# A change to a kernel

A Trainium2 kernel in Tile. Each change is traced through the code before it is run; then its result is given, and at the end why.

## The inputs

From the reference program:

~~~python
D_MODEL = 1024
BATCH = 1
SEQ = 256
DEPTH = 2
CHUNK = 64
Q_BLOCK = 128
D_MIX = D_MODEL
LRU_WIDTH = D_MIX // 2
LRU_BLOCKS = 8
LRU_BLOCK_W = LRU_WIDTH // LRU_BLOCKS
CONV_W = 4
RG_C = 8.0
ATTN_WIDTH = D_MIX - LRU_WIDTH
DIFF_HEADS = 4
DIFF_VDIM = ATTN_WIDTH // DIFF_HEADS
DIFF_DH = DIFF_VDIM // 2
ROPE_THETA = 10000.0
D_IN = 2 * LRU_WIDTH + 3 * ATTN_WIDTH
D_FF = 3 * D_MODEL
N_EXPERTS = 8
TOP_K = 2
N_DENSE = (DEPTH + 1) // 2
N_MOE = DEPTH // 2
EPS = 1e-6
MAX_OFFSET_CHUNKS = 64
kernel_name = 'hybrid_rglru_diffattn_moe_adaln'
~~~

The reference program's inputs, by name, type and shape:

~~~text
x: float32 [1, 256, 1024]
c: float32 [1, 1024]
positions: int32 [1, 256]
ada_w: float32 [2, 1024, 6144]
ada_b: float32 [2, 6144]
ln1_g: float32 [2, 1024]
ln2_g: float32 [2, 1024]
w_in: float32 [2, 1024, 2560]
conv_w: float32 [2, 4, 512]
conv_b: float32 [2, 512]
gate_a_w: float32 [2, 8, 64, 64]
gate_a_b: float32 [2, 512]
gate_x_w: float32 [2, 8, 64, 64]
gate_x_b: float32 [2, 512]
lru_lambda: float32 [2, 512]
lam_q1: float32 [2, 64]
lam_k1: float32 [2, 64]
lam_q2: float32 [2, 64]
lam_k2: float32 [2, 64]
subln_g: float32 [2, 128]
w_out: float32 [2, 1024, 1024]
ffn_w_gate: float32 [1, 1024, 3072]
ffn_w_up: float32 [1, 1024, 3072]
ffn_w_down: float32 [1, 3072, 1024]
moe_router: float32 [1, 1024, 8]
moe_w_gate: float32 [1, 8, 1024, 3072]
moe_w_up: float32 [1, 8, 1024, 3072]
moe_w_down: float32 [1, 8, 3072, 1024]
final_g: float32 [1024]
~~~

## The kernel

This version passes the check below. Parts that the changes do not touch are left out, as marked.

~~~python
import math
from contextlib import ExitStack
import numpy as np
import concourse.bass as bass
import concourse.tile as tile
from concourse import mybir
F32 = mybir.dt.float32
F32R = mybir.dt.float32r
I32 = mybir.dt.int32
U32 = mybir.dt.uint32
AF = mybir.ActivationFunctionType
ALU = mybir.AluOpType
AX = mybir.AxisListType
PSUM = bass.MemoryType.PSUM
P = 128
D = 1024
S = 256
NT = S // P
NK = D // P
L = 2
H = 4
NE = 8
# ... lines 23 to 28 left out
MORE_RAW = 1
# ... lines 30 to 34 left out
Q_LN1, Q_LN2, Q_CW, Q_CB, Q_BA, Q_BX, Q_LAM, Q_SUB, Q_N = 0, 8, 16, 32, 36, 40, 44, 48, 49
class Kernel:
    def __init__(self, ctx, tc, a):
        self.ctx, self.tc, self.nc, self.a = ctx, tc, tc.nc, a
        ctx.enter_context(tc.manual_schedule())
        self.const = ctx.enter_context(tc.tile_pool(name="const", bufs=1))
        self.rawp = ctx.enter_context(tc.tile_pool(name="rawp", bufs=RAW_BUFS))
        self.whp = ctx.enter_context(tc.tile_pool(name="whp", bufs=SPLIT_BUFS))
        self.wlp = ctx.enter_context(tc.tile_pool(name="wlp", bufs=SPLIT_BUFS))
        self.small = ctx.enter_context(tc.tile_pool(name="small", bufs=2))
        self.more = None
        self.turn = 0
# ... lines 47 to 52 stand in the diff
    def raw_chunk(self, ap):
        pool = self.rawp
        if self.more is not None:
            self.turn = (self.turn + 1) % (RAW_BUFS + MORE_RAW)
            if self.turn < MORE_RAW:
                pool = self.more
        t = pool.tile([P, 4096], F32, tag="raw", name="raw")
        self.nc.sync.dma_start(t, ap)
        return t
    def split_next(self):
# ... lines 63 to 67 left out
        raw = self.stream[c][1][:, h:h + PIECE]
        wh = self.whp.tile([P, PIECE], F32R, tag="wh", name="wh")
        wl = self.wlp.tile([P, PIECE], F32R, tag="wl", name="wl")
        nc.scalar.activation(wh, raw, AF.Copy)
        nc.vector.tensor_tensor(wl, raw, wh.bitcast(F32), op=ALU.subtract)
        for q in range(0, PIECE, 1024):
            self.ready.append((wh[:, q:q + 1024], wl[:, q:q + 1024]))
# ... lines 75 to 81 stand in the diff
            mm(out, lhsT=wh, rhs=xh, start=start, stop=False)
            mm(out, lhsT=wh, rhs=xl, start=False, stop=False)
            mm(out, lhsT=wl, rhs=xh, start=False, stop=stop)
        else:
            mm(out, lhsT=xh, rhs=wh, start=start, stop=False)
            mm(out, lhsT=xh, rhs=wl, start=False, stop=False)
            mm(out, lhsT=xl, rhs=wh, start=False, stop=stop)
    def setup(self, tmp):
        nc, a, const = self.nc, self.a, self.const
        cst = const.tile([P, C_N], F32, name="cst")
        par = const.tile([P, L, Q_N], F32, name="par")
        ccol = const.tile([P, NK], F32, name="ccol")
        self.x = const.tile([P, NT, D], F32, name="x")
        pos = tmp.tile([P, S + NT], I32, name="pos")
# ... lines 96 to 104 left out
        self.ident = cst[:, C_ID:C_ID + P]
# ... lines 106 to 110 left out
        self.par = par
        self.ones = const.tile([P, P], F32, name="ones")
        nc.gpsimd.memset(self.ones, 1.0)
        sc = const.tile([P, NK], F32, name="sc")
# ... lines 115 to 122 left out
        self.sincos = self.pre.tile([P, 2, S], F32, name="sincos")
# ... lines 124 to 151 left out
        nc.vector.tensor_reduce(dots, pr, axis=AX.X, op=ALU.add)
# ... lines 153 to 161 left out
        nc.scalar.activation(u, ab, AF.Exp, scale=-1.0)
# ... lines 163 to 169 left out
        acc = tmp.tile([P, L, 4], F32, tag="spacc", name="spacc")
# ... lines 171 to 174 left out
        nc.vector.tensor_tensor(acc, acc, z, op=ALU.mult)
        nc.vector.tensor_scalar(sp, lamr, -1.0, 0.0, op0=ALU.mult, op1=ALU.max)
        nc.vector.tensor_tensor(sp, sp, acc, op=ALU.add)
# ... lines 178 to 181 left out
        self.subg = const.tile([P, L], F32, name="subg")
        for l in range(L):
            nc.vector.tensor_scalar(self.subg[:, l:l + 1], par[:, l, Q_SUB:Q_SUB + 1], 1.0 - LINIT[l], None,
                                    op0=ALU.mult)
    def load_layer(self, l):
        nc = self.nc
        self.gw = self.pre.tile([P, 8, P], F32, tag="gw", name="gw")
        nc.scalar.dma_start(self.gw, self.a["gw"][l])
        self.rows = []
        for g in range(3):
            row = self.pre.tile([P, 512], F32, tag=f"row{g}", name=f"row{g}")
            nc.gpsimd.memset(row, 0.0)
            nc.scalar.dma_start(row[0:P:32], self.a["adab"][l, :, g])
# ... lines 195 to 201 stand in the diff
                k = 2 * i + kk
                for j in range(4):
                    nc.tensor.matmul(ps[32 * j:32 * j + 32, :], lhsT=self.csil[:, k, :],
                                     rhs=raw[:, kk, j * 512:(j + 1) * 512], start=(k == 0), stop=(k == NK - 1))
                yield
        nc.vector.tensor_tensor(row, ps, row, op=ALU.add)
        yield
    def mod_cols(self, row, w, name):
        nc = self.nc
        cp = self.psum.tile([P, 4, 4], F32, tag="tr", name="colps")
        for q in range(4):
            nc.tensor.matmul(cp[:, q, :], lhsT=row[:, q * P:(q + 1) * P], rhs=self.sel, start=True, stop=True)
        cols = self.small.tile([P, 2, 4], F32, tag=name, name=name, bufs=1)
        nc.vector.tensor_copy(cols, cp[:, :, 2 * w:2 * w + 2].rearrange("p q j -> p j q"))
        return cols.rearrange("p j q -> p (j q)")
    def mod_rows(self, pool, row, w, name):
# ... lines 218 to 224 stand in the diff
    def rsqrt(self, ss, n, cnt, name):
        nc = self.nc
        v = self.small.tile([P, cnt], F32, tag=name + "v", name=name + "v")
        nc.vector.tensor_scalar(v, ss, 1.0 / n, EPS, op0=ALU.mult, op1=ALU.add)
        k = self.small.tile([P, cnt], I32, tag=name + "k", name=name + "k")
        nc.vector.tensor_scalar(k, v.bitcast(I32), 1, None, op0=ALU.arith_shift_right)
# ... lines 231 to 237 stand in the diff
        return y
    def rstd(self, wide):
        nc = self.nc
        ss = self.small.tile([P, NT], F32, tag="ss", name="ss")
        for t in range(NT):
            nc.scalar.activation(wide("junk"), self.x[:, t, :], AF.Square, accum_out=ss[:, t:t + 1])
        return self.rsqrt(ss, D, NT, "rn")
    def normed(self, wide):
        nc = self.nc
        r = self.rstd(wide)
        xn = [wide("xn") for _ in range(NT)]
        for t in range(NT):
            nc.vector.tensor_scalar(xn[t], self.x[:, t, :], r[:, t:t + 1], None, op0=ALU.mult)
        return xn
    def wide(self, name):
        return self.pre.tile([P, D], F32, tag="xn", name=name, bufs=2)
# ... lines 254 to 260 stand in the diff
                                        self.ident)
            hf = pool.tile([P, 2, S], F32, tag=tag, name="hf", bufs=2)
# ... lines 263 to 274 stand in the diff
        if act:
            nc.scalar.activation(hi, src, AF.Copy)
        else:
            nc.vector.tensor_copy(hi, src)
        nc.vector.tensor_tensor(lo, src, hi.bitcast(F32), op=ALU.subtract)
    def gain(self, lng, sc, name):
# ... lines 281 to 297 stand in the diff
            for t in range(len(ps)):
                ts = slice(t * P, (t + 1) * P)
                for kk in range(2):
                    k = 2 * g + kk
                    self.mm3(ps[t], xh[:, k, ts], xl[:, k, ts], wh[:, kk, :], wl[:, kk, :], k == 0, k == NK - 1)
    def rows_of(self, ps, xh, xl, first, last):
        for b in range(4):
            wh, wl = self.quarter(2)
            for t in range(len(ps)):
                ts = slice(t * P, (t + 1) * P)
# ... lines 308 to 392 stand in the diff
        mx = self.small.tile([P, 2, 2], F32, tag="mx", name="mx")
        nc.vector.tensor_reduce(mx, s, axis=AX.X, op=ALU.max, negate=True)
        sm = self.small.tile([P, 2, 2], F32, tag="sums", name="sums")
        for c in range(2):
            for g in range(2):
                nc.scalar.activation(s[:, c, g, :], s[:, c, g, :], AF.Exp, bias=mx[:, c, g:g + 1],
                                     accum_out=sm[:, c, g:g + 1])
        rc = self.small.tile([P, 2, 2], F32, tag="rc", name="rc")
# ... lines 401 to 447 stand in the diff
            for n in range(2):
                ns = slice(n * 512, (n + 1) * 512)
# ... lines 450 to 480 stand in the diff
    def want_glu(self, g, u, d):
        order = []
        for i in range(NU + 1):
            if i < NU:
                order += [g[i], u[i]]
            if i > 0:
                order.append(d[i - 1])
        for ap in order:
            self.want(ap)
    def layer_mix(self, l, fill):
        nc = self.nc
        def run(n):
# ... lines 493 to 550 stand in the diff
                                     start=(b + i == 0), stop=(b + i == NK - 1))
        gate = self.const.tile([P, NT, NE], F32, tag="gates", name="gates")
        mem = self.const.tile([P, NT, NE], F32, tag="member", name="member")
        for t in range(NT):
            lg = small.tile([P, NE], F32, tag="lg", name="lg")
            nc.vector.tensor_copy(lg, lps[t])
            top = small.tile([P, 8], F32, tag="top", name="top")
            idx = small.tile([P, 8], U32, tag="idx", name="idx")
            nc.vector.max(top, lg)
            nc.vector.max_index(idx, top, lg)
            idf = small.tile([P, 2], F32, tag="idf", name="idf")
            nc.vector.tensor_copy(idf, idx[:, 0:2])
            e = small.tile([P, 2], F32, tag="tope", name="tope")
            nc.vector.tensor_scalar(e, top[:, 0:2], top[:, 0:1], None, op0=ALU.subtract)
# ... lines 565 to 576 left out
        rk = self.psum.tile([P, NT + 1, NE], F32, tag="tr", name="rk")
# ... lines 578 to 582 left out
        rank = self.const.tile([P, NT, NE], F32, tag="rank", name="rank")
        nc.vector.scalar_tensor_tensor(rank, rk[:, 0:NT, :], 1.0, mem, op0=ALU.add, op1=ALU.mult)
        nc.vector.tensor_scalar(rank, rank, 1.0, None, op0=ALU.subtract)
# ... lines 586 to 599 left out
    def gather_pair(self, e0, rank, xh, xl):
        nc, work = self.nc, self.work
        pl = work.tile([P, NT, 2 * P], F32R, tag="pl", name="pl", bufs=2)
        for j in range(2):
            self.place(rank, e0 + j, 0, pl, slice(j * P, (j + 1) * P))
        pts = []
        outs = []
        for j in range(2):
            tp = self.psum.tile([P, NT, P], F32, tag="tr", name="plT")
            for t in range(NT):
                nc.tensor.transpose(tp[:, t, :], pl[:, t, j * P:(j + 1) * P].bitcast(F32), self.ident)
            pt = work.tile([P, NT, P], F32R, tag="pt", name="pt", bufs=4)
            nc.scalar.activation(pt, tp, AF.Copy)
            pts.append(pt)
            outs.append((work.tile([P, NK, P], F32R, tag="eh", name="eh", bufs=3),
                         work.tile([P, NK, P], F32R, tag="el", name="el", bufs=3)))
        self.pairs.append((outs, pts))
        for b in range(0, NK, 2):
            ps = self.psum.tile([P, 2, 2 * P], F32, tag="sc", name="gaps")
            for i in range(2):
                bs = slice((b + i) * P, (b + i + 1) * P)
                for n, (src, t) in enumerate(((xh, 0), (xl, 0), (xh, 1), (xl, 1))):
                    nc.tensor.matmul(ps[:, i, :], lhsT=src[:, t, bs], rhs=pl[:, t, :], start=(n == 0),
                                     stop=(n == 3))
            ef = work.tile([P, 2, 2 * P], F32, tag="ef", name="ef", bufs=2)
            for i in range(2):
                nc.scalar.activation(ef[:, i, :], ps[:, i, :], AF.Identity,
                                     scale=self.gain2[:, b + i:b + i + 1], bias=self.shift2[:, b + i:b + i + 1])
            for j in range(2):
                self.cut(outs[j][0][:, b:b + 2, :], outs[j][1][:, b:b + 2, :], ef[:, :, j * P:(j + 1) * P])
            yield
    def scatter(self, e, y, pt, gate):
        nc, work = self.nc, self.work
        parts = []
        for n in range(2):
            ns = slice(n * 512, (n + 1) * 512)
            yf = work.tile([P, 512], F32, tag="yf", name="yf")
            nc.vector.tensor_tensor(yf, y[n], self.g2[:, ns], op=ALU.mult)
            yh = work.tile([P, 512], F32R, tag="yh", name="yh", bufs=2)
# ... lines 639 to 645 stand in the diff
            for t in range(NT):
# ... lines 647 to 655 stand in the diff
        xl = self.moe.tile([P, NT, D], F32R, tag="xl", name="xl")
        self.work = self.moe
        xn = self.normed(lambda name: self.moe.tile([P, D], F32, tag="eh", name=name, bufs=3))
        for t in range(NT):
            self.cut(xh[:, t, :], xl[:, t, :], xn[t], act=True)
        rank, gate = self.route(xn)
# ... lines 662 to 693 stand in the diff
        n = nc.values_load(self.most[0:1, 0:1])
        with tc.If(n > P):
            for e in range(NE):
                self.stream_plain(e, rank, gate, xh, xl)
    def stream_plain(self, e, rank, gate, xh, xl):
        nc, work, a = self.nc, self.work, self.a
        pl = work.tile([P, NT, 2 * P], F32R, tag="pl", name="pl2", bufs=2)[:, :, 0:P]
        self.place(rank, e, P, pl, slice(0, P))
        tp = self.psum.tile([P, NT, P], F32, tag="tr", name="plT2")
        for t in range(NT):
            nc.tensor.transpose(tp[:, t, :], pl[:, t, :].bitcast(F32), self.ident)
        pt = work.tile([P, NT, P], F32R, tag="pt", name="pt2", bufs=4)
        nc.scalar.activation(pt, tp, AF.Copy)
        ef = work.tile([P, NK, P], F32, tag="eh", name="ef2", bufs=3)
        for b in range(0, NK, 4):
            ps = self.psum.tile([P, 4, P], F32, tag="sc", name="gaps2")
# ... lines 710 to 714 left out
            for i in range(4):
                nc.scalar.activation(ef[:, b + i, :], ps[:, i, :], AF.Identity,
                                     scale=self.gain2[:, b + i:b + i + 1], bias=self.shift2[:, b + i:b + i + 1])
        y = [self.psum.tile([P, 512], F32, tag="y", name="yps2") for _ in range(2)]
        for u in range(NU):
# ... lines 720 to 722 left out
                ps = self.psum.tile([P, 512], F32, tag="gu", name="gups2")
# ... lines 724 to 726 left out
            s = work.tile([P, 512], F32, tag="sg", name="sg2", bufs=2)
            nc.scalar.activation(s, pss[0], AF.Silu)
            nc.vector.tensor_tensor(s, s, pss[1], op=ALU.mult)
            tp = self.psum.tile([P, 4, P], F32, tag="tr", name="hT2")
            for b in range(4):
                nc.tensor.transpose(tp[:, b, :], s[:, b * P:(b + 1) * P], self.ident)
            hT = work.tile([P, 4, P], F32, tag="fh", name="fh2", bufs=2)
# ... lines 734 to 739 left out
        for _ in self.scatter(e, y, pt, gate):
# ... lines 741 to 746 left out
        r = self.rstd(lambda name: self.work.tile([P, D], F32, tag="junk", name=name, bufs=2))
# ... lines 748 to 751 left out
    def build(self):
        a, tc = self.a, self.tc
        for l in range(L):
# ... lines 755 to 758 left out
            if l == 0:
                self.want_glu(a["fg"], a["fu"], a["fd"])
            else:
# ... lines 762 to 776 stand in the diff
                    with pool(name="dense", bufs=1) as self.work:
# ... lines 778 to 798 stand in the diff
            t = t.rearrange("p (a b c) -> p a b c", a=shape[1], b=shape[2])
        return t
def layout(i):
    f = lambda v: np.ascontiguousarray(np.asarray(v))
    r = {}
    W = f(i["ada_w"]).reshape(L, 4, 2, P, 3, 2048)
# ... lines 805 to 811 stand in the diff
        w = W[:, :, c].reshape(L, NK, P, 512)
        if n == 3:
            w = w.transpose(0, 2, 1, 3)
        else:
            w = w.reshape(L, NK, P, 4, P).transpose(0, 2, 3, 1, 4)
        out.append(f(w).reshape(L, P, 4096))
    r["win"] = f(np.stack(out, 1))
    rows = lambda w: f(np.moveaxis(w.reshape(w.shape[:-2] + (w.shape[-2] // 512, 4, P, D)), -2, -3)).reshape(
        w.shape[:-2] + (w.shape[-2] // 512, P, 4096))
    colsof = lambda w: f(np.moveaxis(w.reshape(w.shape[:-2] + (NK, P, NU, 512)), (-2, -3, -4), (-4, -3, -2))).reshape(
        w.shape[:-2] + (NU, P, 4096))
    r["wout"] = rows(f(i["w_out"]))
    r["fg"], r["fu"], r["fd"] = colsof(f(i["ffn_w_gate"])[0]), colsof(f(i["ffn_w_up"])[0]), rows(f(i["ffn_w_down"])[0])
# ... lines 825 to 832 left out
    par = np.zeros((P, L, Q_N), np.float32)
# ... lines 834 to 843 left out
    gw = np.zeros((L, P, 8, P), np.float32)
# ... lines 845 to 874 left out
~~~

## The check

Each version is built for the chip and then run in the instruction-level simulator with its race detector on. The run must end, and the outputs must be finite and agree with the reference within bounds. A version can fail by a data race, a semaphore race, a deadlock, NaN or inf, wrong values, a read of memory that it has not written, or a refusal by the build. The simulator fills memory that was never written with NaN and refuses most reads of bytes that still belong to an earlier tile. Tile gives a tile its slot at its first write; tiles of one tag take their slots in the order in which the code first writes them, while other ready work may be reordered; a deadlock over slots is found when the kernel is built. The race detector takes semaphore waits and drains, with what follows from them, as order. Queue order serves between TensorE's matmuls and transposes, except in the row-tile case below; on another engine it does not order a compute instruction's write after an earlier compute instruction's read, whatever the distance. It also counts as data races, when nothing orders them, two engines on one PSUM bank and 32-partition quadrant, reads included; two matmuls from different row tiles of one tiling mode into one bank and quadrant; and two Pool instructions in which different Q7 cores both read or both write the same 16 partitions, the cores being counted from each operand's start partition. A wait on an engine's compute instruction covers its earlier compute instructions. Most reads of SBUF or PSUM bytes last written under another tensor's name are refused, padding included.

## Change 1, to the kernel above

~~~diff
--- before.py
+++ after.py
@@ -47,6 +47,7 @@
         self.stream = []
         self.spos = 0
         self.ready = []
+        self.later = []
         self.dbg = {}
     def want(self, ap):
         self.stream.append([ap, None])
@@ -75,7 +76,20 @@
     def quarter(self, n):
         while len(self.ready) < 1 + AHEAD and self.spos * PIECE < 4096 * len(self.stream):
             self.split_next()
+        self.tick()
         return [w.rearrange("p (a b) -> p a b", a=n) for w in self.ready.pop(0)]
+    def after(self, n, fn):
+        self.later.append([n, fn])
+    def tick(self):
+        for e in self.later:
+            e[0] -= 1
+        due = [e for e in self.later if e[0] <= 0]
+        self.later = [e for e in self.later if e[0] > 0]
+        for e in due:
+            e[1]()
+    def flush(self):
+        while self.later:
+            self.tick()
     def mm3(self, out, xh, xl, wh, wl, start, stop, w_stationary=False):
         mm = self.nc.tensor.matmul
         if w_stationary:
@@ -195,7 +209,7 @@
             self.rows.append(row)
     def ada(self, l, g, row):
         nc = self.nc
-        ps = self.psum.tile([P, 512], F32, tag="gu", name="adaps")
+        ps = self.psum.tile([P, 512], F32, tag="ada", name="adaps")
         for i in range(4):
             raw = self.raw_chunk(self.a["ada"][l, g, i]).rearrange("p (k c) -> p k c", k=2)
             for kk in range(2):
@@ -218,7 +232,7 @@
         nc = self.nc
         out = pool.tile([P, D], F32, tag=name, name=name)
         for jj in range(2):
-            gp = self.psum.tile([P, 512], F32, tag="gu", name="rowps")
+            gp = self.psum.tile([P, 512], F32, tag="row", name="rowps")
             nc.tensor.matmul(gp, lhsT=self.selb[:, 2 * w + jj, :], rhs=row, start=True, stop=True)
             nc.scalar.activation(out[:, jj * 512:(jj + 1) * 512], gp, AF.Copy)
         return out
@@ -231,7 +245,7 @@
         y = self.small.tile([P, cnt], F32, tag=name + "y", name=name + "y")
         nc.vector.tensor_scalar(y.bitcast(I32), k, -1.0, 1597463007.0, op0=ALU.mult, op1=ALU.add)
         u = self.small.tile([P, cnt], F32, tag=name + "u", name=name + "u")
-        for _ in range(4):
+        for _ in range(3):
             nc.vector.tensor_tensor(u, y, y, op=ALU.mult)
             nc.vector.scalar_tensor_tensor(u, u, -0.5, v, op0=ALU.mult, op1=ALU.mult)
             nc.vector.scalar_tensor_tensor(y, u, 1.5, y, op0=ALU.add, op1=ALU.mult)
@@ -254,7 +268,7 @@
     def modulated_blocks(self, pool, tag, xn, gain, shift):
         nc = self.nc
         for b in range(0, NK, 2):
-            ps = self.psum.tile([P, 2, S], F32, tag="acc", name="hps")
+            ps = self.psum.tile([P, 2, S], F32, tag="h", name="hps")
             for i in range(2):
                 for t in range(NT):
                     nc.tensor.transpose(ps[:, i, t * P:(t + 1) * P], xn[t][:, (b + i) * P:(b + i + 1) * P],
@@ -263,12 +277,16 @@
             for i in range(2):
                 nc.scalar.activation(hf[:, i, :], ps[:, i, :], AF.Identity,
                                      scale=gain[:, b + i:b + i + 1], bias=shift[:, b + i:b + i + 1])
-            yield b, hf
+            yield b, ps, hf
     def modulated_T(self, xn, gain, shift):
+        nc = self.nc
         hh = self.pre.tile([P, NK, S], F32R, tag="hh", name="hh")
         hl = self.pre.tile([P, NK, S], F32R, tag="hl", name="hl")
-        for b, hf in self.modulated_blocks(self.pre, "hf", xn, gain, shift):
-            self.cut(hh[:, b:b + 2, :], hl[:, b:b + 2, :], hf)
+        for b, ps, hf in self.modulated_blocks(self.pre, "hf", xn, gain, shift):
+            for i in range(2):
+                nc.scalar.activation(hh[:, b + i, :], ps[:, i, :], AF.Identity,
+                                     scale=gain[:, b + i:b + i + 1], bias=shift[:, b + i:b + i + 1])
+            nc.vector.tensor_tensor(hl[:, b:b + 2, :], hf, hh[:, b:b + 2, :].bitcast(F32), op=ALU.subtract)
         return hh, hl
     def cut(self, hi, lo, src, act=False):
         nc = self.nc
@@ -281,17 +299,17 @@
         g = self.small.tile([P, NK], F32, tag=name, name=name, bufs=1)
         self.nc.vector.scalar_tensor_tensor(g, sc, 1.0, lng, op0=ALU.add, op1=ALU.mult)
         return g
-    def proj_T(self, hh, hl):
-        out = []
-        for _ in range(2):
-            ps = self.psum.tile([P, 2, S], F32, tag="acc", name="zps")
+    def proj_T(self, hh, hl, done):
+        for half in range(2):
+            ps = self.psum.tile([P, 2, S], F32, tag="z", name="zps")
             for m in range(2):
                 wh, wl = self.quarter(NK)
                 for k in range(NK):
                     self.mm3(ps[:, m, :], hh[:, k, :], hl[:, k, :], wh[:, k, :], wl[:, k, :],
                              k == 0, k == NK - 1, w_stationary=True)
-            out.append(ps)
-        return out
+                if m:
+                    done(half, ps)
+                yield
     def columns(self, ps, xh, xl):
         for g in range(4):
             wh, wl = self.quarter(2)
@@ -308,85 +326,91 @@
                 for n in range(2):
                     self.mm3(ps[t][n], xh[:, b, ts], xl[:, b, ts], wh[:, n, :], wl[:, n, :],
                              first and b == 0, last and b == 3)
-    def rope(self, zps, name):
+    def rope(self, za, zb, name):
         nc = self.nc
         out = self.work.tile([P, 2, 2, S], F32, tag=name, name=name)
-        sin, cos = self.sincos[:, 0, :], self.sincos[:, 1, :]
-        for g in range(2):
-            t1 = self.work.tile([P, S], F32, tag="rt1", name="rt1")
-            t2 = self.work.tile([P, S], F32, tag="rt2", name="rt2")
-            za, zb = zps[g][:, 0, :], zps[g][:, 1, :]
-            nc.vector.tensor_tensor(t1, za, cos, op=ALU.mult)
-            nc.vector.tensor_tensor(t2, zb, sin, op=ALU.mult)
-            nc.vector.tensor_tensor(out[:, g, 0, :], t1, t2, op=ALU.subtract)
-            nc.vector.tensor_tensor(t1, zb, cos, op=ALU.mult)
-            nc.vector.tensor_tensor(t2, za, sin, op=ALU.mult)
-            nc.vector.tensor_tensor(out[:, g, 1, :], t1, t2, op=ALU.add)
+        sin, cos = [self.sincos[:, i:i + 1, :].to_broadcast([P, 2, S]) for i in range(2)]
+        t1 = self.work.tile([P, 2, S], F32, tag="rt", name="rt1", bufs=2)
+        t2 = self.work.tile([P, 2, S], F32, tag="rt", name="rt2", bufs=2)
+        nc.vector.tensor_tensor(t1, za, cos, op=ALU.mult)
+        nc.vector.tensor_tensor(t2, zb, sin, op=ALU.mult)
+        nc.vector.tensor_tensor(out[:, 0], t1, t2, op=ALU.subtract)
+        t1 = self.work.tile([P, 2, S], F32, tag="rt", name="rt3", bufs=2)
+        t2 = self.work.tile([P, 2, S], F32, tag="rt", name="rt4", bufs=2)
+        nc.vector.tensor_tensor(t1, zb, cos, op=ALU.mult)
+        nc.vector.tensor_tensor(t2, za, sin, op=ALU.mult)
+        nc.vector.tensor_tensor(out[:, 1], t1, t2, op=ALU.add)
         return out
-    def lru_conv(self, l, zps):
-        nc = self.nc
-        xr = self.work.tile([P, 4, S + 3], F32, tag="xr", name="xr")
-        nc.gpsimd.memset(xr[:, :, 0:3], 0.0)
-        for g in range(2):
-            nc.scalar.activation(xr[:, 2 * g:2 * g + 2, 3:], zps[g], AF.Copy)
-        xc = self.work.tile([P, 4, S], F32, tag="xc", name="xc")
-        for i in range(4):
-            w = self.par[:, l, Q_CW + 4 * i:Q_CW + 4 * i + 4]
-            nc.vector.tensor_scalar(xc[:, i, :], xr[:, i, 0:S], w[:, 0:1], None, op0=ALU.mult)
-            for j in range(1, 4):
+    def lru_conv(self, l, g, zps):
+        nc, par = self.nc, self.par
+        if g == 0:
+            self.xr = self.work.tile([P, 4, S + 3], F32, tag="xr", name="xr")
+            self.xc = self.work.tile([P, 4, S], F32, tag="xc", name="xc")
+            nc.gpsimd.memset(self.xr[:, :, 0:3], 0.0)
+        xr, xc = self.xr, self.xc
+        nc.scalar.activation(xr[:, 2 * g:2 * g + 2, 3:], zps, AF.Copy)
+        for i in (2 * g, 2 * g + 1):
+            w = par[:, l, Q_CW + 4 * i:Q_CW + 4 * i + 4]
+            nc.scalar.activation(xc[:, i, :], zps[:, i % 2, :], AF.Identity, scale=w[:, 3:4],
+                                 bias=par[:, l, Q_CB + i:Q_CB + i + 1])
+        for i in (2 * g, 2 * g + 1):
+            w = par[:, l, Q_CW + 4 * i:Q_CW + 4 * i + 4]
+            for j in range(3):
                 nc.vector.scalar_tensor_tensor(xc[:, i, :], xr[:, i, j:j + S], w[:, j:j + 1], xc[:, i, :],
                                                op0=ALU.mult, op1=ALU.add)
-            nc.vector.tensor_scalar(xc[:, i, :], xc[:, i, :], self.par[:, l, Q_CB + i:Q_CB + i + 1], None,
-                                    op0=ALU.add)
-        return xc
-    def lru_gates(self, l, xc):
-        nc = self.nc
-        gates = []
+    def lru_gates(self, l):
+        nc = self.nc
+        self.gates = []
         for which, qb in ((0, Q_BA), (1, Q_BX)):
             gt = self.work.tile([P, 4, S], F32, tag=f"gate{which}", name=f"gate{which}")
             for g in range(2):
-                ps = self.psum.tile([P, 2, S], F32, tag="gu", name="gps")
+                ps = self.psum.tile([P, 2, S], F32, tag="s", name="gps")
                 for m in range(2):
                     i = 2 * g + m
-                    nc.tensor.matmul(ps[:, m, :], lhsT=self.gw[:, which * 4 + i, :], rhs=xc[:, i, :],
+                    nc.tensor.matmul(ps[:, m, :], lhsT=self.gw[:, which * 4 + i, :], rhs=self.xc[:, i, :],
                                      start=True, stop=True)
                 for m in range(2):
                     i = 2 * g + m
                     nc.scalar.activation(gt[:, i, :], ps[:, m, :], AF.Sigmoid,
                                          bias=self.par[:, l, qb + i:qb + i + 1])
-            gates.append(gt)
-        return gates
-    def lru_scan(self, l, xc, gates, yps, hi, lo):
-        nc = self.nc
-        r, ig = gates
+            self.gates.append(gt)
+    def lru_decay(self, l):
+        nc = self.nc
+        r, ig = self.gates
         th = self.wide("th").rearrange("p (a b) -> p a b", a=4)
         a0 = self.wide("a0").rearrange("p (a b) -> p a b", a=4)
+        self.th, self.a0 = th, a0
         for i in range(4):
             nc.scalar.activation(th[:, i, :], r[:, i, :], AF.Tanh, scale=self.sp4[:, l, i:i + 1])
             nc.scalar.activation(a0[:, i, :], r[:, i, :], AF.Exp, scale=self.spm8[:, l, i:i + 1])
+        nc.vector.tensor_tensor(ig, ig, self.xc, op=ALU.mult)
         nc.vector.scalar_tensor_tensor(th, a0, 1.0, th, op0=ALU.add, op1=ALU.mult)
         nc.vector.tensor_scalar(a0, th, -1.0, 1.0, op0=ALU.mult, op1=ALU.add)
         nc.vector.scalar_tensor_tensor(th, th, 2.0, th, op0=ALU.subtract, op1=ALU.mult)
-        nc.scalar.activation(th, th, AF.Sqrt, scale=-1.0)
-        nc.vector.tensor_tensor(ig, ig, xc, op=ALU.mult)
-        nc.vector.tensor_tensor(ig, ig, th, op=ALU.mult)
-        hs = r
+    def lru_scan(self):
+        nc = self.nc
+        r, ig = self.gates
+        nc.scalar.activation(self.th, self.th, AF.Sqrt, scale=-1.0)
+        nc.vector.tensor_tensor(ig, ig, self.th, op=ALU.mult)
         for i in range(4):
-            nc.vector.tensor_tensor_scan(hs[:, i, :], a0[:, i, :], ig[:, i, :], 0.0, op0=ALU.mult, op1=ALU.add)
-        gy = self.work.tile([P, 4, S + 3], F32, tag="xr", name="gy")[:, :, 0:S]
-        for g in range(2):
-            nc.scalar.activation(gy[:, 2 * g:2 * g + 2, :], yps[g], AF.Gelu_apprx_tanh)
+            nc.vector.tensor_tensor_scan(r[:, i, :], self.a0[:, i, :], ig[:, i, :], 0.0, op0=ALU.mult,
+                                         op1=ALU.add)
+    def lru_out(self, g, yps, hi, lo):
+        nc = self.nc
+        hs = self.gates[0][:, 2 * g:2 * g + 2, :]
+        gy = self.work.tile([P, 2, S], F32, tag="rt", name="gy", bufs=2)
+        nc.scalar.activation(gy, yps, AF.Gelu_apprx_tanh)
         nc.vector.tensor_tensor(hs, hs, gy, op=ALU.mult)
-        self.cut(hi[:, 0:4, :], lo[:, 0:4, :], hs)
+        self.cut(hi[:, 2 * g:2 * g + 2, :], lo[:, 2 * g:2 * g + 2, :], hs)
     def softmax(self, l, qr, kr, hp, t):
         nc = self.nc
         s = self.work.tile([P, 2, 2, S], F32, tag="sm", name="sm", bufs=2)
         for c in range(2):
-            ps = self.psum.tile([P, 2, S], F32, tag="gu", name="sps")
+            ps = self.psum.tile([P, 2, S], F32, tag="s", name="sps")
             rows = slice(32 * (2 * hp + c), 32 * (2 * hp + c) + 32)
             for g in range(2):
                 for b in range(2):
-                    nc.tensor.matmul(ps[:, g, :], lhsT=qr[rows, g, b, t * P:(t + 1) * P], rhs=kr[rows, g, b, :],
+                    nc.tensor.matmul(ps[:, g, :], lhsT=qr[rows, b, g, t * P:(t + 1) * P], rhs=kr[rows, b, g, :],
                                      start=(b == 0), stop=(b == 1))
             nc.vector.scalar_tensor_tensor(s[:, c], ps, SCALE, self.mask[:, t:t + 1, :].to_broadcast([P, 2, S]),
                                            op0=ALU.mult, op1=ALU.add)
@@ -401,47 +425,44 @@
         nc.vector.reciprocal(rc, sm)
         nc.vector.tensor_scalar(rc[:, 1], rc[:, 1], self.nlam[:, l:l + 1], None, op0=ALU.mult)
         for g in range(2):
-            nc.vector.tensor_scalar(s[:, 1, g, :], s[:, 1, g, :], rc[:, 1, g:g + 1], None, op0=ALU.mult)
+            nc.scalar.activation(s[:, 1, g, :], s[:, 1, g, :], AF.Copy, scale=rc[:, 1, g:g + 1])
             nc.vector.scalar_tensor_tensor(s[:, 0, g, :], s[:, 0, g, :], rc[:, 0, g:g + 1], s[:, 1, g, :],
                                            op0=ALU.mult, op1=ALU.add)
         return s[:, 0]
-    def attend(self, l, qr, kr, v, hi, lo):
-        nc = self.nc
-        for t in range(NT):
-            ops = self.psum.tile([P, H, P], F32, tag="acc", name="ops")
-            for hp in range(2):
-                s = self.softmax(l, qr, kr, hp, t)
-                tp = self.psum.tile([P, 2, NT, P], F32, tag="tr", name="pT")
-                for g in range(2):
-                    for j in range(NT):
-                        nc.tensor.transpose(tp[:, g, j, :], s[:, g, j * P:(j + 1) * P], self.ident)
-                pT = self.work.tile([P, 2, NT, P], F32, tag="pT", name="pTs")
-                nc.scalar.activation(pT, tp, AF.Copy)
-                for g in range(2):
-                    h = hp + 2 * g
-                    for j in range(NT):
-                        nc.tensor.matmul(ops[:, h, :], lhsT=pT[:, g, j, :], rhs=v[:, j, h * P:(h + 1) * P],
-                                         start=(j == 0), stop=(j == NT - 1))
-            o = self.work.tile([P, H, P], F32, tag="o", name="o", bufs=3)
-            nc.scalar.activation(o, ops, AF.Copy)
-            ss = self.small.tile([P, H], F32, tag="oss", name="oss")
-            junk = self.work.tile([P, H, P], F32, tag="o", name="oj", bufs=3)
-            nc.vector.tensor_tensor(junk, o, o, op=ALU.mult)
-            nc.vector.tensor_reduce(ss, junk, axis=AX.X, op=ALU.add)
-            r = self.rsqrt(ss, P, H, "ro")
-            nc.vector.tensor_tensor(o, o, r[:, :, None].to_broadcast([P, H, P]), op=ALU.mult)
-            tp = self.psum.tile([P, H, P], F32, tag="tr", name="oT")
-            for h in range(H):
-                nc.tensor.transpose(tp[:, h, :], o[:, h, :], self.ident)
-            of = self.work.tile([P, H, P], F32, tag="o", name="of", bufs=3)
-            nc.vector.tensor_scalar(of, tp, self.subg[:, l:l + 1], None, op0=ALU.mult)
-            self.cut(hi[:, 4:8, t * P:(t + 1) * P], lo[:, 4:8, t * P:(t + 1) * P], of)
-    def out_proj(self, hi, lo, grow):
-        nc = self.nc
-        ps = [[self.psum.tile([P, 512], F32, tag="acc", name="wops") for _ in range(2)] for _ in range(NT)]
-        for c in range(2):
-            self.rows_of(ps, hi[:, 4 * c:4 * c + 4], lo[:, 4 * c:4 * c + 4], c == 0, c == 1)
-        self.residual(ps, grow)
+    def attend(self, hp, s, v, ops):
+        nc = self.nc
+        tp = self.psum.tile([P, 2, NT, P], F32, tag="tr", name="pT")
+        for g in range(2):
+            for j in range(NT):
+                nc.tensor.transpose(tp[:, g, j, :], s[:, g, j * P:(j + 1) * P], self.ident)
+        pT = self.work.tile([P, 2, NT, P], F32, tag="pT", name="pTs")
+        nc.scalar.activation(pT, tp, AF.Copy)
+        for g in range(2):
+            h = hp + 2 * g
+            for j in range(NT):
+                nc.tensor.matmul(ops[:, h, :], lhsT=pT[:, g, j, :], rhs=v[:, j, h * P:(h + 1) * P],
+                                 start=(j == 0), stop=(j == NT - 1))
+    def head_norm(self, ops):
+        nc = self.nc
+        ss = self.small.tile([P, H], F32, tag="oss", name="oss")
+        o = self.work.tile([P, H, P], F32, tag="o", name="o", bufs=2)
+        for h in range(H):
+            nc.scalar.activation(o[:, h, :], ops[:, h, :], AF.Square, accum_out=ss[:, h:h + 1])
+        r = self.rsqrt(ss, P, H, "ro")
+        o = self.work.tile([P, H, P], F32, tag="o", name="o", bufs=2)
+        nc.vector.tensor_tensor(o, ops, r[:, :, None].to_broadcast([P, H, P]), op=ALU.mult)
+        return o
+    def heads_T(self, l, t, o, hi, lo):
+        nc = self.nc
+        ts = slice(t * P, (t + 1) * P)
+        tp = self.psum.tile([P, H, P], F32, tag="tr", name="oT")
+        for h in range(H):
+            nc.tensor.transpose(tp[:, h, :], o[:, h, :], self.ident)
+        nc.scalar.activation(hi[:, 4:8, ts], tp, AF.Copy, scale=self.subg[:, l:l + 1])
+        nc.vector.scalar_tensor_tensor(lo[:, 4:8, ts], tp, self.subg[:, l:l + 1], hi[:, 4:8, ts].bitcast(F32),
+                                       op0=ALU.mult, op1=ALU.subtract)
+    def out_proj(self, c, ps, hi, lo):
+        self.rows_of(ps, hi[:, 4 * c:4 * c + 4], lo[:, 4 * c:4 * c + 4], c == 0, c == 1)
     def residual(self, ps, grow):
         nc = self.nc
         for t in range(NT):
@@ -450,31 +471,30 @@
                 tmp = self.work.tile([P, 512], F32, tag="sm", name="res", bufs=2)
                 nc.vector.tensor_tensor(tmp, ps[t][n], grow[:, ns], op=ALU.mult)
                 nc.vector.tensor_tensor(self.x[:, t, ns], self.x[:, t, ns], tmp, op=ALU.add)
-    def glu_unit(self, nt, xh, xl):
-        nc = self.nc
-        res = []
-        sg = []
-        for which in range(2):
-            ps = [self.psum.tile([P, 512], F32, tag="gu", name="gups") for _ in range(nt)]
-            self.columns(ps, xh, xl)
+    def glu_unit(self, u, nt, xh, xl):
+        nc = self.nc
+        hh = self.work.tile([P, 4, nt * P], F32R, tag="fh", name="fh", bufs=2)
+        hl = self.work.tile([P, 4, nt * P], F32R, tag="fl", name="fl", bufs=2)
+        sg = [self.work.tile([P, 512], F32, tag="sg", name="sg", bufs=2) for t in range(nt)]
+        gate = [self.psum.tile([P, 512], F32, tag="gu", name="gps") for _ in range(nt)]
+        self.columns(gate, xh, xl)
+        def act():
             for t in range(nt):
-                if which == 0:
-                    s = self.work.tile([P, 512], F32, tag="sg", name="sg", bufs=2)
-                    nc.scalar.activation(s, ps[t], AF.Silu)
-                    sg.append(s)
-                else:
-                    nc.vector.tensor_tensor(sg[t], sg[t], ps[t], op=ALU.mult)
-        return sg
-    def hidden_T(self, hs):
-        nc = self.nc
-        n = len(hs) * P
-        hh = self.work.tile([P, 4, n], F32R, tag="fh", name="fh", bufs=2)
-        hl = self.work.tile([P, 4, n], F32R, tag="fl", name="fl", bufs=2)
-        for t, h in enumerate(hs):
+                nc.scalar.activation(sg[t], gate[t], AF.Silu)
+        self.after(1, act)
+        up = [self.psum.tile([P, 512], F32, tag="gu", name="ups") for _ in range(nt)]
+        self.columns(up, xh, xl)
+        def mul():
+            for t in range(nt):
+                nc.vector.tensor_tensor(sg[t], sg[t], up[t], op=ALU.mult)
+        def flip(t):
             tp = self.psum.tile([P, 4, P], F32, tag="tr", name="hT")
             for b in range(4):
-                nc.tensor.transpose(tp[:, b, :], h[:, b * P:(b + 1) * P], self.ident)
-            self.cut(hh[:, :, t * P:(t + 1) * P], hl[:, :, t * P:(t + 1) * P], tp, act=True)
+                nc.tensor.transpose(tp[:, b, :], sg[t][:, b * P:(b + 1) * P], self.ident)
+            self.after(1, lambda: self.cut(hh[:, :, t * P:(t + 1) * P], hl[:, :, t * P:(t + 1) * P], tp, act=True))
+        self.after(1, mul)
+        for t in range(nt):
+            self.after(2 + t, lambda t=t: flip(t))
         return hh, hl
     def down_unit(self, u, ps, hT):
         self.rows_of(ps, hT[0], hT[1], u == 0, u == NU - 1)
@@ -493,58 +513,103 @@
             for _ in range(n):
                 next(fill, None)
         hh, hl = self.modulated_T(self.normed(self.wide), self.gain1, self.shift1)
-        q = self.proj_T(hh, hl)
-        qr = self.rope(q, "qr")
-        k = self.proj_T(hh, hl)
-        kr = self.rope(k, "kr")
-        xr = self.proj_T(hh, hl)
-        xc = self.lru_conv(l, xr)
-        gates = self.lru_gates(l, xc)
-        vps = [self.psum.tile([P, 512], F32, tag="acc", name="vps") for _ in range(NT)]
+        got = {}
+        def put(name, then=None):
+            def done(half, ps):
+                got[name, half] = ps
+                if then is not None:
+                    then(half, ps)
+            return done
+        def roped(name):
+            def then(half, ps):
+                if half:
+                    def fn():
+                        got[name] = self.rope(got[name, 0], got[name, 1], name)
+                    self.after(1, fn)
+            return then
+        def soft(t, hp):
+            got["s", t, hp] = self.softmax(l, got["q"], got["k"], hp, t)
+        def att(t, hp):
+            if hp == 0:
+                got["o", t] = self.psum.tile([P, H, P], F32, tag="o", name="ops")
+            self.attend(hp, got["s", t, hp], v, got["o", t])
+        def norm(t):
+            got["on", t] = self.head_norm(got["o", t])
+        for _ in self.proj_T(hh, hl, put("q", roped("q"))):
+            pass
+        for _ in self.proj_T(hh, hl, put("k", roped("k"))):
+            pass
+        for _ in self.proj_T(hh, hl, put("x", lambda g, ps: self.after(1, lambda: self.lru_conv(l, g, ps)))):
+            pass
+        vps = [self.psum.tile([P, 512], F32, tag="z", name="vps") for _ in range(NT)]
+        v = self.work.tile([P, NT, 512], F32, tag="v", name="v")
+        def copy_v():
+            for t in range(NT):
+                nc.scalar.activation(v[:, t, :], vps[t], AF.Copy)
+        self.after(3, lambda: self.lru_gates(l))
+        self.after(4, lambda: soft(0, 0))
         self.columns(vps, hh, hl)
-        v = self.work.tile([P, NT, 512], F32, tag="v", name="v")
-        for t in range(NT):
-            nc.scalar.activation(v[:, t, :], vps[t], AF.Copy)
-        y = self.proj_T(hh, hl)
+        self.after(1, copy_v)
+        self.after(2, lambda: soft(0, 1))
+        self.after(3, lambda: self.lru_decay(l))
+        self.after(4, lambda: att(0, 0))
+        for _ in self.proj_T(hh, hl, put("y")):
+            pass
         mh = self.pre.tile([P, NK, S], F32R, tag="hh", name="mh")
         ml = self.pre.tile([P, NK, S], F32R, tag="hl", name="ml")
-        self.lru_scan(l, xc, gates, y, mh, ml)
-        run(9)
-        self.attend(l, qr, kr, v, mh, ml)
-        run(1000)
-        if l == 0 and "mh" in self.dbg:
-            nc.sync.dma_start(self.dbg["mh"], mh.bitcast(F32))
+        self.flush()
+        soft(1, 0)
+        att(0, 1)
+        norm(0)
+        run(2)
+        soft(1, 1)
+        self.lru_scan()
+        run(2)
+        att(1, 0)
+        self.heads_T(l, 0, got["on", 0], mh, ml)
+        run(3)
+        att(1, 1)
+        for g in range(2):
+            self.lru_out(g, got["y", g], mh, ml)
+        norm(1)
+        run(100)
         g1 = self.mod_rows(self.pre, self.rows[1], 0, "g1")
-        self.out_proj(mh, ml, g1)
-        self.g2 = self.mod_rows(self.const, self.rows[2], 1, "g2")
+        ps = [[self.psum.tile([P, 512], F32, tag="wo", name="wops") for _ in range(2)] for _ in range(NT)]
+        self.out_proj(0, ps, mh, ml)
+        self.heads_T(l, 1, got["on", 1], mh, ml)
+        self.out_proj(1, ps, mh, ml)
+        self.residual(ps, g1)
     def first_mod(self, l):
         for _ in self.ada(l, 0, self.rows[0]):
             pass
         self.shift1 = self.mod_cols(self.rows[0], 0, "shift1")
         sc = self.mod_cols(self.rows[0], 1, "scale1")
         self.gain1 = self.gain(self.par[:, l, Q_LN1:Q_LN1 + NK], sc, "gain1")
-    def rest_mod(self, l):
-        yield from self.ada(l, 1, self.rows[1])
-        yield from self.ada(l, 2, self.rows[2])
+    def last_mod(self, l):
+        for _ in self.ada(l, 2, self.rows[2]):
+            pass
         self.shift2 = self.mod_cols(self.rows[1], 1, "shift2")
         sc = self.mod_cols(self.rows[2], 0, "scale2")
         self.gain2 = self.gain(self.par[:, l, Q_LN2:Q_LN2 + NK], sc, "gain2")
-        yield
+    def second_gate(self):
+        self.g2 = self.mod_rows(self.const, self.rows[2], 1, "g2")
     def dense(self):
         hh, hl = self.modulated_T(self.normed(self.wide), self.gain2, self.shift2)
         ps = [[self.psum.tile([P, 512], F32, tag="acc", name="dps") for _ in range(2)] for _ in range(NT)]
         hT = None
+        self.second_gate()
         for u in range(NU):
-            hs = self.glu_unit(NT, hh, hl)
+            new = self.glu_unit(u, NT, hh, hl)
             if hT is not None:
                 self.down_unit(u - 1, ps, hT)
-            hT = self.hidden_T(hs)
+            hT = new
+        self.flush()
         self.down_unit(NU - 1, ps, hT)
         self.residual(ps, self.g2)
     def route(self, xn):
         nc, small = self.nc, self.small
-        lps = [self.psum.tile([P, NE], F32, tag="y", name="lps") for _ in range(NT)]
-        for b, hf in self.modulated_blocks(self.work, "ef", xn, self.gain2, self.shift2):
+        lps = [self.psum.tile([P, NE], F32, tag="gu", name="lps") for _ in range(NT)]
+        for b, ps, hf in self.modulated_blocks(self.work, "ef", xn, self.gain2, self.shift2):
             for t in range(NT):
                 for i in range(2):
                     nc.tensor.matmul(lps[t], lhsT=hf[:, i, t * P:(t + 1) * P], rhs=self.rout[:, b + i, :],
@@ -639,7 +704,7 @@
             yl = work.tile([P, 512], F32R, tag="yl", name="yl", bufs=2)
             self.cut(yh, yl, yf, act=True)
             parts.append((yh, yl))
-        yield
+            yield
         for n in range(2):
             ns = slice(n * 512, (n + 1) * 512)
             yh, yl = parts[n]
@@ -647,9 +712,17 @@
                 ps = self.psum.tile([P, 512], F32, tag="sc", name="scps")
                 nc.tensor.matmul(ps, lhsT=pt[:, t, :], rhs=yh, start=True, stop=False)
                 nc.tensor.matmul(ps, lhsT=pt[:, t, :], rhs=yl, start=False, stop=True)
+                yield
                 nc.vector.scalar_tensor_tensor(self.x[:, t, ns], ps, gate[:, t, e:e + 1], self.x[:, t, ns],
                                                op0=ALU.mult, op1=ALU.add)
-                yield
+    def spread(self, first, every, steps):
+        def fn():
+            try:
+                next(steps)
+            except StopIteration:
+                return
+            self.after(every, fn)
+        self.after(first, fn)
     def experts(self):
         nc, a = self.nc, self.a
         xh = self.moe.tile([P, NT, D], F32R, tag="xh", name="xh")
@@ -662,32 +735,24 @@
         self.pairs = []
         for _ in self.gather_pair(0, rank, xh, xl):
             pass
-        prev = None
-        gather = iter(())
-        scat = iter(())
+        self.second_gate()
         for e in range(NE):
             outs, pts = self.pairs[e // 2]
             eh, el = outs[e % 2]
             if e % 2 == 1 and e + 1 < NE:
-                gather = self.gather_pair(e + 1, rank, xh, xl)
+                self.spread(16, 8, self.gather_pair(e + 1, rank, xh, xl))
             y = [self.psum.tile([P, 512], F32, tag="y", name="yps") for _ in range(2)]
             hT = None
             for u in range(NU):
-                hs = self.glu_unit(1, eh, el)
+                new = self.glu_unit(u, 1, eh, el)
                 if hT is not None:
                     self.down_unit(u - 1, [y], hT)
-                hT = self.hidden_T(hs)
-                next(gather, None)
-                next(scat, None)
+                hT = new
+            if e == NE - 1:
+                self.flush()
             self.down_unit(NU - 1, [y], hT)
-            for _ in scat:
-                pass
-            for _ in gather:
-                pass
-            scat = self.scatter(e, y, pts[e % 2], gate)
-            next(scat)
-        for _ in scat:
-            pass
+            self.spread(1, 1, self.scatter(e, y, pts[e % 2], gate))
+        self.flush()
         self.overflow(rank, gate, xh, xl)
     def overflow(self, rank, gate, xh, xl):
         nc, tc, a = self.nc, self.tc, self.a
@@ -762,15 +827,18 @@
                 for e in range(NE):
                     self.want_glu(a["mg"][e], a["mu"][e], a["md"][e])
         pool = tc.tile_pool
-        with pool(name="psA", bufs=1, space=PSUM) as ps, pool(name="pre", bufs=1) as self.pre:
-            self.psum = PsPool(ps, dict(gu=3, acc=4, tr=1))
+        ps = self.ctx.enter_context(pool(name="psum", bufs=1, space=PSUM))
+        self.psum = Banks(ps, dict(ada=[0], s=[1, 2], z=[3, 4, 5], o=[6], tr=[7], wo=[1, 3, 4, 5], row=[2],
+                                   h=[3, 4, 5, 6], gu=[0, 1, 2], acc=[3, 4, 5, 6], y=[3, 4], sc=[5, 6]))
+        with pool(name="pre", bufs=1) as self.pre:
             with pool(name="setup", bufs=1) as tmp:
                 self.setup(tmp)
             for l in range(L):
                 self.load_layer(l)
                 self.first_mod(l)
                 with pool(name="mix", bufs=1) as self.work:
-                    self.layer_mix(l, self.rest_mod(l))
+                    self.layer_mix(l, self.ada(l, 1, self.rows[1]))
+                    self.last_mod(l)
                 if l == 0:
                     if "x1" in self.dbg:
                         self.nc.sync.dma_start(self.dbg["x1"], self.x)
@@ -778,21 +846,19 @@
                         self.dense()
                     if "x2" in self.dbg:
                         self.nc.sync.dma_start(self.dbg["x2"], self.x)
-        with pool(name="psB", bufs=1, space=PSUM) as ps:
-            self.psum = PsPool(ps, dict(gu=3, y=2, sc=2, tr=1, acc=("sc", 2)))
-            with pool(name="more", bufs=MORE_RAW) as self.more, pool(name="moe", bufs=1) as self.moe:
-                self.experts()
+        with pool(name="more", bufs=MORE_RAW) as self.more, pool(name="moe", bufs=1) as self.moe:
+            self.experts()
         with pool(name="fin", bufs=1) as self.work:
             self.final()
-class PsPool:
-    def __init__(self, pool, bufs):
-        self.pool, self.bufs = pool, bufs
+class Banks:
+    def __init__(self, pool, uses):
+        self.pool, self.uses, self.at = pool, uses, {u: 0 for u in uses}
     def tile(self, shape, dtype, tag, name):
-        b = self.bufs[tag]
-        if isinstance(b, tuple):
-            tag, b = b
+        banks = self.uses[tag]
+        b = banks[self.at[tag] % len(banks)]
+        self.at[tag] += 1
         n = int(np.prod(shape[1:]))
-        t = self.pool.tile([P, 512], dtype, tag=tag, name=name, bufs=b)[:, :n]
+        t = self.pool.tile([P, 512], dtype, tag=f"bank{b}", name=name, bufs=1)[:, :n]
         if len(shape) == 3:
             t = t.rearrange("p (a b) -> p a b", a=shape[1])
         if len(shape) == 4:
@@ -805,7 +871,7 @@
     r["ada"] = f(W.transpose(0, 4, 1, 3, 2, 5)).reshape(L, 3, 4, P, 4096)
     r["adab"] = f(f(i["ada_b"]).reshape(L, 3, 4, 512).transpose(0, 2, 1, 3))
     W = f(i["w_in"])
-    qk = np.arange(512).reshape(2, 4, 2, 32).transpose(0, 2, 1, 3).ravel()
+    qk = np.arange(512).reshape(2, 4, 2, 32).transpose(2, 0, 1, 3).ravel()
     cols = [1024 + qk, 1536 + qk, np.arange(512), 2048 + np.arange(512), 512 + np.arange(512)]
     out = []
     for n, c in enumerate(cols):
~~~

### Trace

1. The hunks, in order.
- `later`, `after`, `tick`, `flush`: callbacks run inside `quarter`.
- `ada`, `mod_rows`: PSUM tags "ada" and "row".
- `rsqrt`: three Newton rounds.
- `modulated_blocks`/`modulated_T`: tag "h"; yields `ps`; `hh` comes straight from PSUM.
- `proj_T`: generator, tag "z". `rope`: both halves at once, tag "rt" with 2 slots.
- `lru_*`: split up; the fourth tap and the bias move to ScalarE.
- `softmax`: index order `b, g`; a ScalarE scale.
- `attend`, `head_norm`, `heads_T`, `out_proj`: split.
- `glu_unit`: delayed act, mul, flip, cut.
- `layer_mix`: new order. `last_mod` follows it; `second_gate` moves to `dense` and `experts`.
- `route`: `lps` on "gu". `scatter`: yields before the read. `spread`: drives gather and scatter.
- `build`: one PSUM pool for the whole kernel; `Banks` has one tag per bank. `layout`: `qk` transposed.

2. Layout of q and k. Index = g·256 + x·64 + b·32 + d. The new `transpose(2, 0, 1, 3)` gives half = b, m = g, partition x·32+d. `rope(got[name, 0], got[name, 1], name)` takes b=0 and b=1 as `za`, `zb`, each [P, 2, S] over g, and writes `out[:, 0]` and `out[:, 1]`. `qr[rows, b, g, ...]` matches, so this closes. Tag "rt": `rt3` and `rt4` are first written after the subtract has used `t1`, `t2`.

3. Banks "z" = 3, 4, 5 in layer 0: q 3,4; k 5,3; x 4,5; v 3,4; y 5,3. Is any bank rewritten before its reader appears in the code? Rope q is due at the first k tick, before k's second half takes 3. Rope k is due at the first x tick, before x's second half takes 5. `lru_conv(0)` is due at x tick 3, before v takes 4; `copy_v` at y tick 1, before y takes 3. Layer 1 starts one bank on, with the same relations. Closed by `self.tick()` standing before the pop and the matmuls.

4. Bank 6 holds `ops`. `norm(0)` reads it before `att(1, 0)` writes the next one. Tag "o" with 2 slots: `heads_T(l, 0, ...)` reads `on0` before `norm(1)` needs that slot. Banks 1 and 2: the four gate tiles and then two per softmax keep parity. Row tiles 32·(2hp+c) return to a bank only after the DVE read of the previous tile, so the release separates them. "wo" = 1,3,4,5 follows `lru_out`, which has read y.

5. Conv: `xc = z*w[3] + cb`, then taps 0 to 2; this equals the old sum. `lru_conv(1)` runs at v tick 1 and the gates at tick 3. Decay holds both "xn" slots until `lru_scan`; no `wide` call comes between. Newton: the seed error of about 3.4e-2 goes to 1.8e-3, 5e-6, then below fp32 rounding.

6. New operands. `scale=rc[...]` and `scale=self.subg[...]` are [P, 1] pointers on ScalarE; the Trainium skill's ScalarE page allows pointer scale with SBUF or PSUM input. `heads_T` has one PSUM tensor, `tp`, beside SBUF `hi`; VectorE's limit of one PSUM tensor input is kept.

7. `glu_unit` with nt=2, banks 0,1,2. Unit 0: gate 0,1; up 2,0. `act` is emitted at the first up tick, before `up[1]` writes bank 0. Unit 1: gate 1,2; `mul` is emitted before bank 2 is rewritten. "sg" is freed by flips at ticks 2 and 3, before the next `act`.

8. Bank 7 in the same unit. `flip(0)` at tick 2 appends cut 0 after `flip(1)`, so at tick 3 `due = [flip1, cut0]`. The transpose of flip 1 takes bank 7 while cut 0, which frees it, comes later in the code. Is that a cycle? Flip 1 emits only TensorE work; cut 0 is ScalarE and VectorE work on `tp` 0, and no instruction between them on those engines needs flip 1. TensorE can wait while cut 0 runs. This closes so long as ready work on other engines proceeds.

9. Gather on bank 7: its first step also puts `activation(pt, tp)` on ScalarE, which could sit ahead of a cut. It is due at tick 16 of an odd expert. Unit 0's flip and cut fall at ticks 10 and 11, unit 1's at 18 and 19. No overlap.

10. Scatter and gather on banks 5, 6: scatter ends by tick 7 and gather starts at 16. `next(steps)` reads the old `ps` before the next tile's write. `y` is read at ticks 1 and 2; the next expert writes banks 3 and 4 after tick 16. "eh" has 3 slots: one live expert and two new ones at odd e.

11. `second_gate` and its operands. `self.g2 = self.mod_rows(self.const, self.rows[2], 1, "g2")`, whose matmul has `rhs=row`. The rows come from `load_layer`: `row = self.pre.tile([P, 512], F32, tag=f"row{g}", ...)`, so they belong to pool "pre". In `dense` that pool is open, since `dense` runs within the layer loop.

12. In `experts` it is not. The loop sits under `with pool(name="pre", bufs=1) as self.pre:`; `with pool(name="more", ...) as self.more, pool(name="moe", ...)` stands at the outer indentation, after that block ends. So layer 1's `rows[2]` is read after "pre" has closed and "more" and "moe" have been opened. Before the change `g2` was formed in `layer_mix`, with "pre" open. Does anything keep the row alive? `self.rows` keeps only the Python handle. `shift2` and `gain2` are copies in `self.small` and are safe; `g2` is not yet computed.

13. What follows at slot level? A tile's release depends on all its accessors, which now include the two `rowps` matmuls in `experts`. Those come after `gather_pair(0, ...)` and `route` on TensorE, and these read `xh`, `xl`, `xn` and `pl`, tiles of "moe". If the closed pool's space must be released before "moe" tiles are first written, `xh` waits for `rows[2]`, its release waits for the `second_gate` matmul, and that stands on TensorE behind matmuls that need `xh`: a cycle. Where "pre"'s bytes are simply handed over at the close, the row may be overwritten, and the read is of another tile's data. A builder that rejects a tile of a closed pool is a third way.

14. Could the overlap be harmless? `rows` stand early in "pre" after `sincos` and `gw`, about 12 KiB in all by the printed tags, and "more" takes 16 KiB. If "more" lies just there, its raw tile is first written later, by a stream load, and that tile need form no cycle. The placement and the handling of closed pools are not printed, so this escape stays open.

15. Weighing. PSUM rotation, arithmetic, layout and callbacks close; bank 7's flip-before-cut is the second risk, also a slot matter. The one clear fault is step 12: a read of a "pre" tile after its pool has ended, with "moe" work ahead of it on TensorE. The forecast is failure, most likely as a slot cycle found at the build; the next likeliest is a refused read of bytes now belonging to another tile.

Verdict before the run: it deadlocks (chance of passing: 22 in 100).

### Result

The version deadlocked.

~~~text
DeadlockException: Deadlock detected!
Tile raw_4529 (needed by I-4530, InstDMACopy from kernel.py::61) is waiting for a slot of tag 'raw' (without tag= or offset=, a tile's tag is its name) of pool 'rawp' (bufs=4); all of that tag's slots are held by raw_4013, raw_4387, raw_4431, raw_4478.
If the tiles on a line above must be live at the same time, raise bufs= for their tag or give some of them another tag.
  line 936, in kernel: with tile.TileContext(nc) as tc, ExitStack() as ctx:
~~~

## Trying a fix

Steps 12 and 13 found this. The numbers suggest raw_4013 was prefetched before `experts`; its last piece, and raw_4387, raw_4431 and raw_4478, wait behind the stalled prologue, so raw_4529 finds all four slots taken. Layer 1's `second_gate` must run while "pre" is open.

~~~diff
--- before.py
+++ after.py
@@ -736,5 +736,4 @@
         for _ in self.gather_pair(0, rank, xh, xl):
             pass
-        self.second_gate()
         for e in range(NE):
             outs, pts = self.pairs[e // 2]
@@ -840,4 +839,6 @@
                     self.layer_mix(l, self.ada(l, 1, self.rows[1]))
                     self.last_mod(l)
+                    if l > 0:
+                        self.second_gate()
                 if l == 0:
                     if "x1" in self.dbg:
~~~

The last reads of `rows[2]` now precede every "moe" tile, so closing "pre" waits for nothing behind it. `g2` lies in `const`; layer 0's copy was last read in `residual`, and bank 2 is free after the `g1` rows. `dense` keeps its delayed call. The remaining risk is a second fault in the delayed expert callbacks or their banks, hidden because the build stopped before simulation. Chance of passing: 80 in 100.

The patched version passed the check.

The run confirms that forming layer 1's `g2` before "pre" closes removes the deadlock, and the check finds no second fault; the patched version was not run on a chip. The patch cures the fault. It gives up only the later place of layer 1's call in `experts`; `dense` keeps its own. "must run while "pre" is open" is too strong: a longer-lived row would do too. The prefetch of `raw_4013` rests on left-out lines.

## Why change 1 failed

A tile's release depends on all its accessors. A read placed after a pool's end therefore still holds the tile's bytes, and, by default, the first write of every tile of a newer pool that lies on the closed pool's bytes waits for it. Here the read stood on TensorE behind matmuls that need "moe" tiles. How the pools are placed is not printed, and the message names neither the row nor a "moe" tile, so which tile waited on the row is inferred; the patch, which moves only this read, bears out the rest. Before the change, `layer_mix` formed `g2` with "pre" open, so the row's last read came before any "moe" tile was written.

On a chip. The build stops while the instructions are being ordered, so no program exists and nothing reaches a chip.

The trace in hindsight. The forecast was right, and steps 11 to 13 decided it. Step 13 left three outcomes open; the result settles on the cycle, though the message shows it at `rawp` and not at `xh`. Step 14's "about 12 KiB in all" adds up for `sincos`, `gw` and three rows, but `load_layer` follows `setup`, whose lines are partly left out, so the placement was a guess. Its escape did not occur. Step 8's doubt, flip 1 before cut 0 on bank 7, is settled: the patched version keeps that order and passes.

To carry over. When a change moves a computation later in a Tile kernel, check that every tile it reads belongs to a pool still open there. Where one does not, check that nothing which must come before the read waits for the closed pool's space, such as the first write of a newer pool's tile.
